# A change to a kernel

A Trainium2 kernel in Tile for eight cores. Each change is traced through the code before it is run; then its result is given, and at the end why.

## The inputs

From the reference program:

~~~python
D_MODEL = 1024
BATCH = 1
SEQ = 256
DEPTH = 2
D_MIX = D_MODEL
GLA_HEADS = 4
GLA_DV = D_MIX // 2 // GLA_HEADS
GLA_DK = GLA_DV // 2
GLA_RANK = 16
GLA_GATE_NORM = 16.0
HG_HEADS = 4
HG_DK = 128
HG_DV = D_MIX // 2 // HG_HEADS
CHUNK = 64
D_FF_DENSE = 2816
N_EXPERTS = 8
TOP_K = 2
D_FF_EXPERT = 3584
PLE_DIM = 256
EPS = 1e-6
HEAD_EPS = 1e-5
F_MIN = 1e-6
GLA_QK = GLA_HEADS * GLA_DK
GLA_V = GLA_HEADS * GLA_DV
HG_K = HG_HEADS * HG_DK
HG_V = HG_HEADS * HG_DV
IN_SPLIT_SIZES = (GLA_QK, GLA_QK, GLA_V, GLA_V, GLA_RANK, GLA_RANK,
                  HG_K, HG_K, HG_K, HG_V, HG_V)
D_IN_PROJ = sum(IN_SPLIT_SIZES)
kernel_name = "hybrid_gla_hgrn2_moe_bidir_encoder"
_drawn_inputs = setup_float32
def setup_float32(seed: int = 0) -> dict:
    key = jax.random.key(0)
    ks = jax.random.split(key, 24)
    f32 = jnp.float32
    def nrm(k, shape, fan_in):
        return jax.random.normal(k, shape, f32) * (fan_in ** -0.5)
    def gain(k, shape):
        return 1.0 + 0.05 * jax.random.normal(k, shape, f32)
    n_dense = (DEPTH + 1) // 2
    n_moe = DEPTH // 2
    return {
        "x": jax.random.normal(ks[0], (BATCH, SEQ, D_MODEL), f32),
        "p": jax.random.normal(ks[1], (DEPTH, BATCH, SEQ, PLE_DIM), f32),
        "w_in": nrm(ks[2], (DEPTH, D_MODEL, D_IN_PROJ), D_MODEL),
        "gla_wg2": nrm(ks[3], (DEPTH, 2, GLA_RANK, GLA_QK), GLA_RANK),
        "gla_bg": 0.1 * jax.random.normal(ks[4], (DEPTH, 2, GLA_QK), f32),
        "hg_lb_logits": jax.random.normal(ks[5], (DEPTH, 2, HG_K), f32),
        "gla_onorm": gain(ks[6], (DEPTH, GLA_DV)),
        "hg_onorm": gain(ks[7], (DEPTH, HG_DV)),
        "w_out": nrm(ks[8], (DEPTH, D_MIX, D_MODEL), D_MIX),
        "norm_mix": gain(ks[9], (DEPTH, D_MODEL)),
        "norm_ffn": gain(ks[10], (DEPTH, D_MODEL)),
        "w_dense_gate": nrm(ks[11], (n_dense, D_MODEL, D_FF_DENSE), D_MODEL),
        "w_dense_up": nrm(ks[12], (n_dense, D_MODEL, D_FF_DENSE), D_MODEL),
        "w_dense_down": nrm(ks[13], (n_dense, D_FF_DENSE, D_MODEL), D_FF_DENSE),
        "w_router": nrm(ks[14], (n_moe, D_MODEL, N_EXPERTS), D_MODEL),
        "w_exp_gate": nrm(ks[15], (n_moe, N_EXPERTS, D_MODEL, D_FF_EXPERT), D_MODEL),
        "w_exp_up": nrm(ks[16], (n_moe, N_EXPERTS, D_MODEL, D_FF_EXPERT), D_MODEL),
        "w_exp_down": nrm(ks[17], (n_moe, N_EXPERTS, D_FF_EXPERT, D_MODEL), D_FF_EXPERT),
        "w_ple_proj": nrm(ks[18], (DEPTH, PLE_DIM, D_MODEL), PLE_DIM),
        "w_ple_gate": nrm(ks[19], (DEPTH, D_MODEL, D_MODEL), D_MODEL),
        "norm_ple": gain(ks[20], (DEPTH, D_MODEL)),
        "norm_final": gain(ks[21], (D_MODEL,)),
    }
def setup_float32(seed=0):
    import zlib
    import numpy as np
    out = dict(_drawn_inputs(seed))
    spreads = {}
    factors = {}
    for name, (base, spread) in spreads.items():
        noise = np.random.default_rng([zlib.crc32(name.encode()), seed]).standard_normal(out[name].shape)
        drawn = base * np.exp(spread * noise) if base else spread * noise
        out[name] = __import__('jax').numpy.asarray(drawn.astype(out[name].dtype))
    for name, factor in factors.items():
        out[name] = (out[name] * factor).astype(out[name].dtype)
    return out
def setup_inputs():
    return {k: jnp.asarray(v).astype(jnp.bfloat16) for k, v in setup_float32(0).items()}
~~~

## The kernel

This version passes the check below. Parts that the changes do not touch are left out, as marked.

~~~python
import numpy as np
import concourse.bass as bass
from concourse import mybir
BF = mybir.dt.bfloat16
F32 = mybir.dt.float32
AF = mybir.ActivationFunctionType
ALU = mybir.AluOpType
EX = ("core_a", "core_b", "hbm")
GROUPS = [list(range(8))]
D = 1024
HALVES = (64, 32, 16, 8, 4)
def input_shard_spec():
# ... lines 13 to 42 left out
        on = np.ones((128, 128), np.float32)
# ... lines 44 to 46 left out
        out.append(np.concatenate(cols, axis=1))
    return np.stack(out)
def kernel(tc, ins, outs):
# ... lines 50 to 53 left out
    NPL = 16
# ... lines 55 to 69 left out
    ):
# ... lines 71 to 79 left out
        def issue(budget=1e9, after=None):
            while jobs and budget > 0.4:
                o, a = jobs.pop(0)
                budget -= cost(o)
                d = nc.sync.dma_start(out=o, in_=a)
                if after is not None:
                    tc.add_manual_dep(
                        d.ins, after.ins.name, mybir.DependencyInfo(mybir.DependencyClass.Sync, mybir.DependencyReason.DATA), reason="loads beside the exchange"
                    )
                    after = None
        sdma = nc.scalar.dma_start
        def yone():
# ... lines 92 to 100 stand in the diff
        nc.sync.dma_start(out=xt[:, 0, :], in_=ins["x"][0, 0:128, :])
        sdma(out=xt[:, 1, :], in_=ins["x"][0, 128:256, :])
        def load_win(l):
            w = wp.tile([128, 8, 784], BF, name="win", tag="win")
            src = ins["w_in"][l].rearrange("(k p) c -> p k c", p=128)
# ... lines 106 to 122 left out
        def load_square(name, l, tag):
            w = wp.tile([128, 8, 1024], BF, name=tag, tag=tag)
            src = ins[name][l].rearrange("(k p) c -> p k c", p=128)
# ... lines 126 to 132 left out
        idn = keep.tile([128, 128], BF, name="idn")
        sdma(out=idn[:], in_=eye[:, :])
        rows = keep.tile([128, 128], BF, name="rows")
        wide = keep.tile([128, 512], BF, name="wide")
# ... lines 137 to 149 left out
        dc = keep.tile([128, NPL, 128], BF, name="dc")
# ... lines 151 to 162 left out
        wr = keep.tile([128, 8, 8], BF, name="wr")
# ... lines 164 to 168 left out
        wout0 = load_square("w_out", 0, "wout")
        wdg = wp.tile([128, 8, 352], BF, name="wdg")
        dma(out=wdg[:], in_=ins["w_dense_gate"][0].rearrange("(k p) f -> p k f", p=128))
        wdu = wp.tile([128, 8, 352], BF, name="wdu")
        dma(out=wdu[:], in_=ins["w_dense_up"][0].rearrange("(k p) f -> p k f", p=128))
        wdd = wp.tile([128, 3, 1024], BF, name="wdd")
        dma(out=wdd[:, 0:2, :], in_=ins["w_dense_down"][0, 0:256, :].rearrange("(k p) c -> p k c", p=128))
        dma(out=wdd[0:96, 2, :], in_=ins["w_dense_down"][0, 256:352, :])
# ... lines 177 to 182 stand in the diff
        nc.vector.memset(onesv[:], 1.0 / 128)
        epsD = keep.tile([128, 1], F32, name="epsD")
        nc.vector.memset(epsD[:], 1e-6)
        epsH = keep.tile([128, 1], F32, name="epsH")
        nc.vector.memset(epsH[:], 1e-5)
        vecs = keep.tile([128, 128], F32, name="vecs")
        mixw = keep.tile([128, 16], F32, name="mixw")
        def warm(n):
# ... lines 191 to 196 stand in the diff
        nfin = vecs[:, 48:56]
        def rstd_of(ps, eps, dst, scale=1.0):
            nc.scalar.activation(dst, ps, AF.Ln, bias=eps, scale=scale)
            nc.scalar.activation(dst, dst, AF.Exp, scale=-0.5)
# ... lines 201 to 207 stand in the diff
        nc.vector.tensor_tensor_reduce(junk2[:], xt[:, 1, :], xt[:, 1, :], 1.0, 0.0, ALU.mult, ALU.add, ss[:, 1:2])
        rs = wk.tile([128, 2], F32, name="rs")
        rstd_of(ss[:], epsD[:], rs[:], scale=1.0 / 1024)
        nc.vector.tensor_copy(mixw[:], pt[:, 0:16])
        xs = wk2.tile([128, 2, 1024], BF, name="xs", tag="sm1")
        for j in range(2):
            nc.vector.tensor_scalar(xs[:, j, :], xt[:, j, :], rs[:, j : j + 1], None, ALU.mult)
        uT = wk.tile([128, 8, 256], BF, name="uT", tag="t4b")
# ... lines 216 to 223 left out
        hres = keep.tile([128, 8, 32], F32, name="hres")
        hf = hres[:].rearrange("p k t -> p (k t)")
# ... lines 226 to 239 left out
        def lower_bounds():
# ... lines 241 to 257 left out
            nc.vector.tensor_tensor(lbt[:, 3, :], lbt[:, 1, :], lbt[:, 2, :], ALU.mult)
        def local_norm(wvec, dst):
            sq = wk2.tile([128, 8, 32], BF, name="sq")
            nc.vector.tensor_tensor(sq[:], hres[:], hres[:], ALU.mult)
            p = one()
            for k in range(8):
                nc.tensor.matmul(p[:, 0:32], onesd[:], sq[:, k, :], start=k == 0, stop=k == 7)
            rr = wk2.tile([128, 32], F32, name="rr")
# ... lines 266 to 276 stand in the diff
            ph = one()
            for j in range(2):
                for k in range(8):
                    mm(ph[:, 128 * j : 128 * j + 128], u(k, j), win[:, k, 144:272], start=k == 0, stop=k == 7)
# ... lines 281 to 283 left out
            pga = one()
# ... lines 285 to 287 left out
            pk = one()
            for c, w0, sw in ((0, 16, 0), (128, 16, 1), (256, 80, 0)):
                for k in range(8):
                    for j in range(2):
                        mm(pk[64 * j : 64 * j + 64, c : c + 128], win[:, k, w0 : w0 + 64], u(k, 1 - j if sw else j), start=k == 0, stop=k == 7, tile_position=(0, 64 * j))
            gm = wk2.tile([128, 3, 128], F32, name="gm")
            nc.scalar.activation(gm[:, 1, :], ga, AF.Abs)
            nc.vector.tensor_scalar(gm[:, 0, :], ga, -460.0, 0.0, ALU.max, ALU.min)
            nc.scalar.activation(gm[:, 1, :], gm[:, 1, :], AF.Exp, scale=-1.0)
            nc.scalar.activation(gm[:, 2, :], gm[:, 1, :], AF.Ln, bias=1.0)
            gg = wk2.tile([128, 2, 64], BF, name="gg")
            nc.vector.tensor_tensor(gg[:].rearrange("p a b -> p (a b)"), gm[:, 0, :], gm[:, 2, :], ALU.subtract)
            zz = [wk.tile([128, 1024], F32, name=n, tag=n) for n in ("z", "e", "sg")]
# ... lines 301 to 307 stand in the diff
            if l == 0:
# ... lines 309 to 323 stand in the diff
                else:
                    mm(pes[0][:, 0:128], lw, dc[:, 1, :], start=True, stop=True, **pos)
                    mm(pes[0][:, 128:256], lw, dc[:, 0, :], start=True, stop=True, **pos)
                    mm(pes[0][:, 256:512], lw, dc[:, 3:5, :], start=True, stop=True, **pos)
                mm(pes[1], lw, dc[:, 5:9, :], start=True, stop=True, **pos)
# ... lines 329 to 341 stand in the diff
            b7 = [128, 7, 128]
# ... lines 343 to 372 stand in the diff
                sl = slice(128 * j, 128 * j + 128)
                nc.vector.tensor_tensor(qt2[:, j], ehg[j][:, 1:8, :], hq[:, sl].unsqueeze(1).to_broadcast(b7), ALU.mult)
                nc.vector.tensor_tensor(kt2[:, j], ehg[j][:, 0:7, :], hk[:, sl].unsqueeze(1).to_broadcast(b7), ALU.mult)
            pl = [(2, 1), (3, 2), (4, 3), (5, 4), (6, 5), (0, 6)]
            def scores(kx_, kk, qq, sm, j):
                p1 = one()
                p2 = one()
                mm(p2[:, 0:128], kx_, qq(0), start=True, stop=True)
                for i in range(2):
                    mm(p2[:, 128 + 128 * i : 256 + 128 * i], kk(pl[4 + i][0]), qq(pl[4 + i][1]), start=True, stop=True)
                for i in range(4):
                    mm(p1[:, 128 * i : 128 * i + 128], kk(pl[i][0]), qq(pl[i][1]), start=True, stop=True)
                raw = wk2.tile([128, 2, 128], BF, name="raw", bufs=2)
                nc.scalar.copy(raw[:].rearrange("p a b -> p (a b)"), p2[:, 128:384])
                nc.gpsimd.tensor_tensor(sm[:, j, 5:7, :], raw[:], dc[:, 13:15, :], ALU.mult)
                nc.scalar.activation(sm[:, j, 4, :], p2[:, 0:128], AF.Copy, scale=fwdcol if j else bwdcol)
                nc.vector.tensor_tensor(sm[:, j, 0:4, :], p1[:].rearrange("p (a b) -> p a b", b=128), dc[:, 9:13, :], ALU.mult)
                return p2
# ... lines 391 to 405 stand in the diff
            pv = one()
            for j in range(2):
                for k in range(8):
# ... lines 409 to 475 stand in the diff
            nc.vector.tensor_tensor(
                gz[:].rearrange("p (m t) -> p m t", t=32), pg[:, 0:256].rearrange("p (m t) -> p m t", t=32), rr[:].unsqueeze(1).to_broadcast([128, 8, 32]), ALU.mult
            )
            nc.scalar.activation(gz[:], gz[:], AF.Tanh, scale=0.5)
# ... lines 480 to 527 stand in the diff
            def load_unit(fp, tag=None):
                if tag == "dense":
                    t = [wp.tile([128, 2048], BF, name="u" + x, tag=x)[:] for x in ("wdg", "wdu", "wdd")]
                elif tag:
# ... lines 532 to 537 left out
                ed_ = t[2].rearrange("p (k c) -> p k c", c=1024)
                for t_, w_ in ((eg_, wge), (eu_, wue)):
                    for h in range(2):
                        dma(out=t_[:, 4 * h : 4 * h + 4, :], in_=w_[:, 4 * h : 4 * h + 4, 256 * fp : 256 * fp + 256])
# ... lines 542 to 547 stand in the diff
                    issue(7.9, sent)
                    own_tokens()
                else:
                    units.append(load_unit(5, "win"))
                    issue(7.4, sent)
            ple0 = []
# ... lines 554 to 556 left out
            vi = local_norm(nffn(0), v[:])
            win1 = load_win(1)
            def beside_v0():
# ... lines 560 to 606 stand in the diff
            units.append(load_unit(6, "wout"))
            for fp in range(7, 13):
# ... lines 609 to 637 stand in the diff
            for j in range(2):
                nc.vector.max(mx[:, j, :], lg[:, j, :])
            b28 = [128, 2, 8]
            nc.vector.tensor_tensor(ex[:, 0], lg[:], mx[:, :, 0:1].to_broadcast(b28), ALU.subtract)
# ... lines 642 to 648 stand in the diff
            nc.vector.tensor_tensor(ex[:, 1], ex[:, 1], sel[:].unsqueeze(1).to_broadcast(b28), ALU.mult)
            mown = sc[:, 2, :]
            nc.vector.reduce_sum(mown, ex[:, 1], axis=mybir.AxisListType.X)
            mbf = wk.tile([128, 2], BF, name="mbf")
            nc.vector.tensor_copy(mbf[:], mown)
            ppos = one()
# ... lines 655 to 659 left out
            pos = wk.tile([128, 4], F32, name="pos")
            nc.vector.tensor_copy(pos[:, 0:3], ppos[:, 0:3])
            cnt = wk.tile([128, 1], mybir.dt.int32, name="cnt")
            nc.vector.tensor_copy(cnt[:], pos[:, 2:3])
            gow = sc[:, 3, :]
            nc.vector.tensor_tensor(ex[:, 0], ex[:, 0], ex[:, 1], ALU.mult)
            nc.vector.reduce_sum(gow, ex[:, 0], axis=mybir.AxisListType.X)
# ... lines 667 to 673 stand in the diff
                sgt = wk.tile([128, 2, n], BF, name="sgt", tag="sgt")
                for j in range(2):
                    nc.vector.tensor_scalar(st[:, j, :], iot[:, i0 : i0 + n], pos[:, j : j + 1], mown[:, j : j + 1], ALU.is_equal, ALU.mult)
                vg = wk.tile([128, 8, n], BF, name="vg", tag="t2a")
                pvs = [one(), one()]
                for k in range(8):
                    for j in range(2):
                        mm(pvs[k // 4][:, 128 * (k % 4) : 128 * (k % 4) + n], vtok[:, j, 128 * k : 128 * k + 128], st[:, j, :], start=j == 0, stop=j == 1)
# ... lines 682 to 685 left out
                pg = one()
# ... lines 687 to 714 left out
                ys = wk.tile([128, 1024], BF, name="ys", tag="t4b")
                nc.scalar.copy(ys[0:n, 0:512], yp[0][0:n, :])
                nc.vector.tensor_copy(ys[0:n, 512:1024], yp[1][0:n, :])
                for mp in range(4):
                    pd = one()
# ... lines 720 to 733 stand in the diff
                u = load_unit(fp)
                issue()
                jobs.extend(kept)
# ... lines 737 to 739 left out
            prs = [ple_proj(1, ple1[1])]
            with tc.If(many > CAP):
                expert_pass(CAP, 128, reload)
# ... lines 743 to 758 stand in the diff
~~~

## The check

Each version is built for the chip and then run in the instruction-level simulator with its race detector on. The run must end, and the outputs must be finite and agree with the reference within bounds. A version can fail by a data race, a semaphore race, a deadlock, NaN or inf, wrong values, a read of memory that it has not written, or a refusal by the build. The simulator fills memory that was never written with NaN and refuses most reads of bytes that still belong to an earlier tile. Tile gives a tile its slot at its first write; tiles of one tag take their slots in the order in which the code first writes them, while other ready work may be reordered; a deadlock over slots is found when the kernel is built.

## Change 1, to the kernel above

~~~diff
--- before.py
+++ after.py
@@ -92,9 +92,10 @@
             return pp.tile([128, 512], F32, name="y", tag="y", bufs=2)
         def one():
             return pp.tile([128, 512], F32, name="b", tag="b", bufs=6)
-        recv_o = [keep.tile([128, 8, 3, 32], BF, name=f"recv_o{l}") for l in range(2)]
-        recv_v = [keep.tile([128, 8, 8, 32], BF, name="recv_v")] * 2
-        recv_p = [keep.tile([128, 8, 8, 32], BF, name="recv_p")] * 2
+        recv_a = [keep.tile([128, 8, 2, 32], BF, name=f"recv_a{l}") for l in range(2)]
+        recv_b = [keep.tile([128, 8, 32], BF, name=f"recv_b{l}") for l in range(2)]
+        recv_v = keep.tile([128, 8, 8, 32], BF, name="recv_v")
+        recv_p = [keep.tile([128, 8, 4, 32], BF, name=f"recv_p{h}") for h in range(2)]
         recv_u = keep.tile([128, 8, 8, 32], BF, name="recv_u")
         recv_f = recv_u[:].rearrange("p k r t -> p k (r t)")
         xt = wk2.tile([128, 2, 1024], BF, name="xt", tag="sm0")
@@ -177,6 +178,8 @@
         issue()
         ones = keep.tile([128, 128], BF, name="ones")
         nc.vector.memset(ones[:], 1.0)
+        zer = keep.tile([1, 128], BF, name="zer")
+        nc.vector.memset(zer[:], 0.0)
         onesd = keep.tile([128, 128], BF, name="onesd")
         nc.vector.memset(onesd[:], 1.0 / 1024)
         onesv = keep.tile([128, 128], BF, name="onesv")
@@ -191,6 +194,9 @@
             p = one()
             for i in range(n):
                 nc.tensor.matmul(p[:], onesd[:], wide[:], start=True, stop=True)
+        def opened(p, n):
+            nc.tensor.matmul(p[:, 0:n], zer[:], wide[0:1, 0:n], start=True, stop=False)
+            return p
         nmix = lambda l, k: mixw[:, 8 * l + k : 8 * l + k + 1]
         nffn = lambda l: vecs[:, 16 + 8 * l : 24 + 8 * l]
         nple = lambda l: vecs[:, 32 + 8 * l : 40 + 8 * l]
@@ -201,7 +207,7 @@
         ss = wk.tile([128, 2], F32, name="ss")
         junk = wk.tile([128, 1024], BF, name="junk", tag="t2a")
         junk2 = wk2.tile([128, 1024], BF, name="junk2", tag="sm1")
-        warm(13)
+        warm(9)
         pt = one()
         nc.tensor.matmul(pt[:, 0:16], rows[0:16, :], idn[0:16, 0:16], start=True, stop=True)
         nc.scalar.activation(junk[:], xt[:, 0, :], AF.Square, accum_out=ss[:, 0:1])
@@ -266,11 +272,14 @@
             rstd_of(p[:, 0:32], epsD[:], rr[:])
             hw = wk2.tile([128, 8, 32], F32, name="hw")
             nc.gpsimd.tensor_tensor(hw[:], hres[:], wvec.unsqueeze(2).to_broadcast([128, 8, 32]), ALU.mult)
-            return nc.vector.tensor_tensor(dst, hw[:], rr[:].unsqueeze(1).to_broadcast([128, 8, 32]), ALU.mult)
+            for h in range(2):
+                i = nc.vector.tensor_tensor(dst[:, 4 * h : 4 * h + 4], hw[:, 4 * h : 4 * h + 4], rr[:].unsqueeze(1).to_broadcast([128, 4, 32]), ALU.mult)
+            return i
         def mixer(l, u, win, g2, wout):
             mm = nc.tensor.matmul
             as3 = lambda a: a.rearrange("p (s t) -> p s t", t=32)
-            send = wk2.tile([128, 8, 3, 32], BF, name="send")
+            send_a = wk2.tile([128, 8, 2, 32], BF, name="send_a")
+            send_b = wk2.tile([128, 8, 32], BF, name="send_b")
             pa = one()
             for k in range(8):
                 mm(pa[0:16, 0:256], win[:, k, 0:16], u(k), start=k == 0, stop=k == 7)
@@ -301,7 +310,7 @@
             z, e, sg = zz
             gh = wk2.tile([128, 2, 128], BF, name="gh")
             ghf = gh[:].rearrange("p a b -> p (a b)")
-            t4 = slice(768, 1024)
+            t1, t2, t4 = slice(512, 768), slice(0, 512), slice(768, 1024)
             nc.vector.tensor_scalar(z[:, t4], ph[:, 0:256], -44.0, None, ALU.max)
             nc.scalar.activation(e[:, t4], z[:, t4], AF.Exp, scale=-1.0)
             nc.scalar.activation(sg[:, t4], e[:, t4], AF.Ln, bias=1.0)
@@ -309,15 +318,12 @@
                 nc.vector.tensor_scalar(ghf, sg[:, t4], -1.0, float(np.log(1e-6)), ALU.mult, ALU.max)
             else:
                 nc.scalar.activation(sg[:, t4], sg[:, t4], AF.Exp, scale=-1.0)
-            def forget_tail():
                 s3 = sg[:, t4].rearrange("p (a b) -> p a b", a=2)
                 nc.vector.tensor_tensor(s3, s3, lbt[:, 3:4, :].to_broadcast([128, 2, 128]), ALU.mult)
                 nc.vector.tensor_tensor(s3, s3, lbt[:, 2:3, :].to_broadcast([128, 2, 128]), ALU.add)
                 nc.vector.tensor_scalar(sg[:, t4], sg[:, t4], 1e-6, None, ALU.max)
-                nc.scalar.activation(ghf, sg[:, t4], AF.Ln)
             gkq = wk2.tile([128, 3, 128], BF, name="gkq")
-            nc.vector.tensor_copy(gkq[:, 0:2, :].rearrange("p a b -> p (a b)"), pk[:, 0:256])
-            nc.scalar.activation(gkq[:, 2, :], pk[:, 256:384], AF.Copy, scale=0.125)
+            nc.vector.tensor_copy(gkq[:].rearrange("p a b -> p (a b)"), pk[:, 0:384])
             def exps(pes, lw, j, pos):
                 if j == 0:
                     mm(pes[0], lw, dc[:, 1:5, :], start=True, stop=True, **pos)
@@ -329,13 +335,37 @@
             pe = [yone(), yone()]
             for j in range(2):
                 exps([p[64 * j : 64 * j + 64, :] for p in pe], gg[:, j, :], j, dict(tile_position=(0, 64 * j)))
+            px = one()
             for j in range(2):
-                mm(pk[64 * j : 64 * j + 64, 384:512], gg[:, 1 - j, :], dc[:, 0 if j == 0 else 2, :], start=True, stop=True, tile_position=(0, 64 * j))
+                mm(px[64 * j : 64 * j + 64, 0:128], gg[:, 1 - j, :], dc[:, 0 if j == 0 else 2, :], start=True, stop=True, tile_position=(0, 64 * j))
+            ehg = []
+            def hg_exps(j):
+                ps = [yone(), yone()] if j else [one(), one()]
+                exps([p[:] for p in ps], gh[:, j, :], j, {})
+                return ps
+            def hg_decays(ps):
+                eh = wk2.tile([128, 8, 128], BF, name="ee", bufs=3)
+                for i in range(2):
+                    nc.scalar.activation(eh[:, 4 * i : 4 * i + 4, :].rearrange("p a b -> p (a b)"), ps[i][:], AF.Exp)
+                ehg.append(eh)
+            if l == 0:
+                pe0 = hg_exps(0)
+            pf = one()
+            for o, c0 in ((0, 144), (256, 272)):
+                for k in range(8):
+                    mm(pf[:, o : o + 256], win[:, k, c0 : c0 + 128], u(k), start=k == 0, stop=k == 7)
+            pr = one()
+            for k in range(8):
+                mm(pr[:, 0:256], win[:, k, 656:784], u(k), start=k == 0, stop=k == 7)
             ee = wk2.tile([128, 8, 128], BF, name="ee", bufs=3)
             for i in range(2):
                 nc.scalar.activation(ee[:, 4 * i : 4 * i + 4, :].rearrange("p a b -> p (a b)"), pe[i][:], AF.Exp, scale=1.0 / 16)
+            if l:
+                nc.scalar.activation(ghf, sg[:, t4], AF.Ln)
+            else:
+                hg_decays(pe0)
             ex = wk2.tile([128, 128], BF, name="ex")
-            nc.scalar.activation(ex[:], pk[:, 384:512], AF.Exp, scale=1.0 / 16)
+            nc.scalar.activation(ex[:], px[:, 0:128], AF.Exp, scale=1.0 / 16)
             qt = wk2.tile([128, 1, 7, 128], BF, name="qt")
             kt = wk2.tile([128, 1, 7, 128], BF, name="kt")
             kx = wk2.tile([128, 128], BF, name="kx")
@@ -343,30 +373,25 @@
             nc.vector.tensor_tensor(qt[:, 0], ee[:, 1:8, :], gkq[:, 2:3, :].to_broadcast(b7), ALU.mult)
             nc.vector.tensor_tensor(kt[:, 0], ee[:, 0:7, :], gkq[:, 0:1, :].to_broadcast(b7), ALU.mult)
             nc.gpsimd.tensor_tensor(kx[:], ex[:], gkq[:, 1, :], ALU.mult)
-            pf = one()
-            for o, c0 in ((0, 144), (256, 272)):
-                for k in range(8):
-                    mm(pf[:, o : o + 256], win[:, k, c0 : c0 + 128], u(k), start=k == 0, stop=k == 7)
-            if l:
-                forget_tail()
             hq = wk2.tile([128, 256], BF, name="hq")
             hk = wk2.tile([128, 256], BF, name="hk")
-            t2 = slice(0, 512)
             nc.vector.tensor_scalar(z[:, t2], pf[:], -44.0, None, ALU.max)
-            nc.scalar.activation(e[:, t2], z[:, t2], AF.Exp, scale=-1.0)
-            nc.scalar.activation(sg[:, t2], e[:, t2], AF.Ln, bias=1.0)
-            nc.scalar.activation(sg[:, t2], sg[:, t2], AF.Exp, scale=-1.0)
+            nc.vector.tensor_scalar(z[:, t1], pr[:, 0:256], -44.0, None, ALU.max)
+            for t in (t2, t1):
+                nc.scalar.activation(e[:, t], z[:, t], AF.Exp, scale=-1.0)
+            for t in (t2, t1):
+                nc.scalar.activation(sg[:, t], e[:, t], AF.Ln, bias=1.0)
+            for t in (t2, t1):
+                nc.scalar.activation(sg[:, t], sg[:, t], AF.Exp, scale=-1.0)
             omlb = 1.0 if l == 0 else lbc[:, 3:4]
             nc.vector.scalar_tensor_tensor(hk[:], e[:, 0:256], omlb, sg[:, 0:256], ALU.mult, ALU.mult)
             nc.vector.scalar_tensor_tensor(hq[:], z[:, 256:512], 128.0**-0.5, sg[:, 256:512], ALU.mult, ALU.mult)
-            ehg = []
-            for j in range(2):
-                pe = [yone(), yone()] if j else [one(), one()]
-                exps([p[:] for p in pe], gh[:, j, :], j, {})
-                eh = wk2.tile([128, 8, 128], BF, name="ee", bufs=3)
-                for i in range(2):
-                    nc.scalar.activation(eh[:, 4 * i : 4 * i + 4, :].rearrange("p a b -> p (a b)"), pe[i][:], AF.Exp)
-                ehg.append(eh)
+            if l:
+                hg_decays(hg_exps(0))
+            hg_decays(hg_exps(1))
+            if l == 0:
+                head_gains()
+            nc.vector.scalar_tensor_tensor(send_a[:, :, 1, :], as3(z[:, t1]), wrow[l][:], as3(sg[:, t1]), ALU.mult, ALU.mult)
             qt2 = wk2.tile([128, 2, 7, 128], BF, name="qt2")
             kt2 = wk2.tile([128, 2, 7, 128], BF, name="kt2")
             def planes(j):
@@ -391,15 +416,14 @@
             def attend(kind, p2, sm, j):
                 vo = 128 * kind
                 o = p2[:, 384:512]
-                for i in range(7):
+                for i in (0, 1, 2, 3, 4, 5, 6):
                     mm(o, vv[:, 1 - j if i == 4 else j, vo : vo + 128], sm[:, j, i, :], start=i == 0, stop=i == 6)
-                return nc.scalar.copy(send[:, 4 * j : 4 * j + 4, kind, :], as3(o))
+                if kind:
+                    return nc.scalar.copy(send_b[:, 4 * j : 4 * j + 4, :], as3(o))
+                return nc.scalar.activation(send_a[:, 4 * j : 4 * j + 4, 0, :], as3(o), AF.Copy, scale=0.125)
             sm = [wk2.tile([128, 2, 7, 128], BF, name=f"sm{i}", tag=f"sm{i}") for i in range(2)]
             sg0 = lambda j: scores(kx[64 * j : 64 * j + 64, :], lambda i: kt[64 * j : 64 * j + 64, 0, i, :], lambda i: qt[64 * j : 64 * j + 64, 0, i, :], sm[0], j)
             sh0 = lambda j: scores(kt2[:, 1 - j, 1, :], lambda i: kt2[:, j, i, :], lambda i: qt2[:, j, i, :], sm[1], j)
-            t1 = slice(512, 768)
-            if l == 0:
-                head_gains()
             pg = [sg0(0), sg0(1)]
             planes(0)
             planes(1)
@@ -409,67 +433,67 @@
                     mm(pv[:, 256 * j : 256 * j + 256], u(k, j), win[:, k, 400:656], start=k == 0, stop=k == 7)
             vv = wk2.tile([128, 2, 256], BF, name="vv")
             nc.scalar.copy(vv[:].rearrange("p a b -> p (a b)"), pv[:])
-            pr = one()
-            for k in range(8):
-                mm(pr[:, 0:256], win[:, k, 656:784], u(k), start=k == 0, stop=k == 7)
-            nc.vector.tensor_scalar(z[:, t1], pr[:, 0:256], -44.0, None, ALU.max)
-            nc.scalar.activation(e[:, t1], z[:, t1], AF.Exp, scale=-1.0)
-            nc.scalar.activation(sg[:, t1], e[:, t1], AF.Ln, bias=1.0)
-            nc.scalar.activation(sg[:, t1], sg[:, t1], AF.Exp, scale=-1.0)
+            attend(0, pg[0], sm[0], 0)
+            sent = attend(0, pg[1], sm[0], 1)
+            cc.remote_dma_broadcast_einops(
+                recv_a[l][:].rearrange("p r a b -> p r (a b)"), send_a[:].rearrange("p r a b -> p r (a b)"), remote_sem=sem["o%da" % l], rearrange="R p S f -> S p R f"
+            )
             ph0 = sh0(0)
-            attend(0, pg[0], sm[0], 0)
-            attend(0, pg[1], sm[0], 1)
             ph1 = sh0(1)
-            nc.vector.scalar_tensor_tensor(send[:, :, 2, :], as3(z[:, t1]), wrow[l][:], as3(sg[:, t1]), ALU.mult, ALU.mult)
             attend(1, ph0, sm[1], 0)
             sent = attend(1, ph1, sm[1], 1)
-            cc.remote_dma_broadcast_einops(
-                recv_o[l][:].rearrange("p r a b -> p r (a b)"), send[:].rearrange("p r a b -> p r (a b)"), remote_sem=sem["o%d" % l], rearrange="R p S f -> S p R f"
-            )
+            cc.remote_dma_broadcast_einops(recv_b[l][:], send_b[:], remote_sem=sem["o%db" % l], rearrange="R p S f -> S p R f")
             after_send(l, sent)
-            cc.wait_inc(sem["o%d" % l], 16, acquire=[recv_o[l][:]])
-            rv = recv_o[l][:].rearrange("p (h d) k t -> p h d k t", d=2)
-            o = wk2.tile([128, 4, 2, 32], F32, name="osum")
-            arrived["o%d" % l] = nc.vector.tensor_tensor(o[:], rv[:, :, 0, 0:2, :], rv[:, :, 1, 0:2, :], ALU.add)
-            osq = wk2.tile([128, 256], BF, name="osq")
-            of = o[:].rearrange("p a b t -> p (a b t)")
-            nc.vector.tensor_tensor(osq[:], of, of, ALU.mult)
+            cc.wait_inc(sem["o%da" % l], 16, acquire=[recv_a[l][:]])
+            cc.wait_inc(sem["o%db" % l], 16, acquire=[recv_b[l][:]])
+            ra = recv_a[l][:].rearrange("p (h d) k t -> p h d k t", d=2)
+            rb = recv_b[l][:].rearrange("p (h d) t -> p h d t", d=2)
+            b4 = lambda a: a.rearrange("p (h t) -> p h t", t=32)
             pn = one()
-            mm(pn[:, 0:256], onesv[:], osq[:], start=True, stop=True)
-            rr = wk2.tile([128, 256], F32, name="rr2")
-            rstd_of(pn[:, 0:256], epsH[:], rr[:])
+            pm = opened(one(), 256)
+            ys = []
             for kind in range(2):
-                nc.vector.tensor_tensor(o[:, :, kind, :], o[:, :, kind, :], rv[:, :, kind, 2, :], ALU.mult)
-            y = wk2.tile([128, 4, 2, 32], BF, name="y")
-            nc.vector.tensor_tensor(y[:].rearrange("p a b t -> p (a b t)"), of, rr[:], ALU.mult)
-            pm = one()
-            for m in range(8):
-                for c in range(8):
-                    mm(pm[:, 32 * m : 32 * m + 32], wout[:, c, 128 * m : 128 * m + 128], y[:, c % 4, c // 4, :], start=c == 0, stop=c == 7)
+                o = wk2.tile([128, 128], F32, name=f"osum{kind}")
+                osq = wk2.tile([128, 128], BF, name=f"osq{kind}")
+                rr = wk2.tile([128, 128], F32, name=f"rro{kind}")
+                y = wk2.tile([128, 4, 32], BF, name=f"y{kind}")
+                o0, o1 = (rb[:, :, 0, :], rb[:, :, 1, :]) if kind else (ra[:, :, 0, 0, :], ra[:, :, 1, 0, :])
+                nc.vector.tensor_tensor(b4(o[:]), o0, o1, ALU.add)
+                nc.vector.tensor_tensor(osq[:], o[:], o[:], ALU.mult)
+                pnk = pn[:, 128 * kind : 128 * kind + 128]
+                mm(pnk, onesv[:], osq[:], start=True, stop=True)
+                rstd_of(pnk, epsH[:], rr[:])
+                nc.vector.tensor_tensor(b4(o[:]), b4(o[:]), ra[:, :, kind, 1, :], ALU.mult)
+                nc.vector.tensor_tensor(y[:].rearrange("p a t -> p (a t)"), o[:], rr[:], ALU.mult)
+                ys.append(y)
+            for c in range(8):
+                for m in range(8):
+                    mm(pm[:, 32 * m : 32 * m + 32], wout[:, c, 128 * m : 128 * m + 128], ys[c // 4][:, c % 4, :], start=False, stop=c + m == 14)
             nc.vector.tensor_tensor(hf, hf, pm[:, 0:256], ALU.add)
         def ple_proj(l, pj):
             pr = one()
             for m in range(8):
                 for c in range(2):
                     nc.tensor.matmul(pr[:, 32 * m : 32 * m + 32], pj[:, c, 128 * m : 128 * m + 128], pT[:, l, c, :], start=c == 0, stop=c == 1)
-            prs = wk2.tile([128, 256], F32, name="prs", tag="osum")
+            prs = wk2.tile([128, 256], F32, name="prs", tag="gm")
             nc.scalar.activation(prs[:], pr[:, 0:256], AF.Copy, scale=0.5)
             return prs
-        def ple(l, w, prs):
+        def ple(l, w, prs, pg):
             mm = nc.tensor.matmul
             u3 = wk2.tile([128, 8, 32], BF, name="u3")
-            nc.vector.tensor_tensor(u3[:], hres[:], nple(l).unsqueeze(2).to_broadcast([128, 8, 32]), ALU.mult)
             sq = wk2.tile([128, 8, 32], BF, name="sq")
-            nc.scalar.activation(sq[:], hres[:], AF.Square)
+            for h in range(2):
+                H = slice(4 * h, 4 * h + 4)
+                nc.vector.tensor_tensor(u3[:, H], hres[:, H], nple(l)[:, H].unsqueeze(2).to_broadcast([128, 4, 32]), ALU.mult)
+                nc.scalar.activation(sq[:, H], hres[:, H], AF.Square)
             ps = one()
-            pg = one()
             rr = wk2.tile([128, 32], F32, name="rr")
-            for m in range(8):
-                for c in range(8):
-                    mm(pg[:, 32 * m : 32 * m + 32], w[:, c, 128 * m : 128 * m + 128], u3[:, c, :], start=c == 0, stop=c == 7)
-                if m == 2:
+            for c in range(8):
+                if c == 4:
                     for k in range(8):
                         mm(ps[:, 0:32], onesd[:], sq[:, k, :], start=k == 0, stop=k == 7)
+                for m in range(8):
+                    mm(pg[:, 32 * m : 32 * m + 32], w[:, c, 128 * m : 128 * m + 128], u3[:, c, :], start=False, stop=c + m == 14)
             rstd_of(ps[:, 0:32], epsD[:], rr[:])
             nc.scalar.preload_act_table_set("silu_and_others")
             gz = wk2.tile([128, 256], F32, name="gz")
@@ -480,48 +504,55 @@
             nc.scalar.preload_act_table_set("natural_log_exp_and_others")
             nc.vector.scalar_tensor_tensor(gz[:], gz[:], 1.0, prs[:], ALU.add, ALU.mult)
             nc.vector.tensor_tensor(hf, hf, gz[:], ALU.add)
-        arrived = {}
-        def gather(dst, src, name, pat="R p f -> S p R f", between=None):
-            cc.remote_dma_broadcast_einops(dst, src, remote_sem=sem[name], repeat=pat)
+        def gather(dst, src, name, pat="R p k t -> S p k R t", between=None):
+            for h in range(2):
+                H = slice(4 * h, 4 * h + 4)
+                cc.remote_dma_broadcast_einops(dst[:, H], src[:, H], remote_sem=sem[name + "ab"[h]], repeat=pat)
             if between:
                 between()
-            cc.wait_inc(sem[name], 16, acquire=[dst])
+            for h in range(2):
+                cc.wait_inc(sem[name + "ab"[h]], 16, acquire=[dst[:, 4 * h : 4 * h + 4]])
         def glu(dst, pg, n, parts):
             eg = wk2.tile([128, 256], F32, name="eg", bufs=2)
             P = slice(0, parts)
             nc.scalar.activation(eg[P, 0:n], pg[P, 0, :], AF.Silu)
             return nc.vector.tensor_tensor(dst, eg[P, 0:n], pg[P, 1, :], ALU.mult)
-        def fold_partials(l, part, between=None):
-            cc.remote_dma_broadcast_einops(recv_p[l][:].rearrange("p r a b -> p r (a b)"), part, remote_sem=sem["p%d" % l], rearrange="R p S f -> S p R f")
-            if between:
-                between()
-            cc.wait_inc(sem["p%d" % l], 16, acquire=[recv_p[l][:]])
-            p = one()
+        def send_partials(l, part, h):
+            cc.remote_dma_broadcast_einops(
+                recv_p[h][:].rearrange("p r a b -> p r (a b)"), part[h].rearrange("p r a b -> p r (a b)"), remote_sem=sem["p%d%s" % (l, "ab"[h])], rearrange="R p S f -> S p R f"
+            )
+        def fold_partials(l):
             n = 5 if l else 8
-            for r in range(n, 8):
-                nc.vector.tensor_tensor(hf, hf, recv_p[l][:, r].rearrange("p a b -> p (a b)"), ALU.add)
-            for r in range(n):
-                arrived["p%d" % l] = nc.tensor.matmul(p[:, 0:256], idn[:], recv_p[l][:, r].rearrange("p a b -> p (a b)"), start=r == 0, stop=r == n - 1)
-            nc.vector.tensor_tensor(hf, hf, p[:, 0:256], ALU.add)
+            for h in range(2):
+                cc.wait_inc(sem["p%d%s" % (l, "ab"[h])], 16, acquire=[recv_p[h][:]])
+            for h in range(2):
+                p = one()
+                hh = hf[:, 128 * h : 128 * h + 128]
+                rp = lambda r: recv_p[h][:, r].rearrange("p a b -> p (a b)")
+                for r in range(n, 8):
+                    nc.vector.tensor_tensor(hh, hh, rp(r), ALU.add)
+                for r in range(n):
+                    nc.tensor.matmul(p[:, 0:128], idn[:], rp(r), start=r == 0, stop=r == n - 1)
+                nc.vector.tensor_tensor(hh, hh, p[:, 0:128], ALU.add)
         wrow = [keep.tile([128, 1], F32, name=f"wrow{l}") for l in range(2)]
         fwdcol = keep.tile([128, 1], F32, name="fwdcol")[:]
         bwdcol = keep.tile([128, 1], F32, name="bwdcol")[:]
+        idm = keep.tile([128, 32], F32, name="idm")
         def head_gains():
             pt = one()
             nc.tensor.matmul(pt[:, 0:128], rows[:], idn[:], start=True, stop=True)
             nc.vector.tensor_copy(vecs[:], pt[:, 0:128])
             nc.vector.tensor_copy(fwdcol, dc[:, 15, 0:1])
+            nc.vector.reduce_sum(idm[:], idn[:].rearrange("p (q t) -> p t q", t=32), axis=mybir.AxisListType.X)
             nc.vector.tensor_copy(bwdcol, dc[:, 15, 1:2])
             for l in range(2):
                 nc.vector.tensor_tensor(wrow[l][:], vecs[:, 56 + l : 57 + l], fwdcol, ALU.mult)
                 nc.vector.scalar_tensor_tensor(wrow[l][:], vecs[:, 58 + l : 59 + l], bwdcol, wrow[l][:], ALU.mult, ALU.add)
-        names = ["o0", "v0", "p0", "u", "o1", "v1", "p1", "f"]
-        shared = [recv_o[0][:], recv_o[1][:], recv_v[0][:], recv_p[0][:], recv_u[:]]
-        with tc.manual_schedule(engines={mybir.EngineType.SP, mybir.EngineType.Activation}), tc.collective(replica_groups=GROUPS, shared_outs=shared, sems=8) as cc:
+        names = [n + h for n in ("o0", "v0", "p0", "u", "o1", "v1", "p1", "f") for h in "ab"]
+        shared = [t[:] for t in recv_a + recv_b + recv_p + [recv_v, recv_u]]
+        with tc.manual_schedule(engines={mybir.EngineType.SP, mybir.EngineType.Activation, mybir.EngineType.PE}), tc.collective(replica_groups=GROUPS, shared_outs=shared, sems=16) as cc:
             sem = dict(zip(names, cc.sems))
-            flat = lambda a: a.rearrange("p a b -> p (a b)")
             flat2 = lambda a: a.rearrange("p a b -> p (a b)")
-            rall = lambda t: t[:].rearrange("p r a b -> p r (a b)")
             wge = ins["w_exp_gate"][0, 0].rearrange("(k p) f -> p k f", p=128)
             wue = ins["w_exp_up"][0, 0].rearrange("(k p) f -> p k f", p=128)
             wde = ins["w_exp_down"][0, 0].rearrange("(f p) c -> p f c", p=128)
@@ -542,6 +573,15 @@
                 for h in range(2):
                     dma(out=ed_[:, h, :], in_=wde[:, 2 * fp + h, :])
                 return eg_, eu_, ed_
+            def new_part():
+                both = wk2.tile([128, 2, 8, 4, 32], BF, name="part", tag="sm1")
+                return [both[:, h] for h in range(2)]
+            def store_part(part, mp, pd, add=False):
+                srcp = pd[:, 0:512].rearrange("p (m s t) -> p s m t", m=2, t=32)
+                dstp = part[mp // 2][:, :, 2 * (mp % 2) : 2 * (mp % 2) + 2, :]
+                if add:
+                    return nc.vector.tensor_tensor(dstp, dstp, srcp, ALU.add)
+                return (nc.vector.tensor_copy if mp % 2 else nc.scalar.copy)(dstp, srcp)
             def after_send(l, sent):
                 if l == 0:
                     ple0.extend(load_ple(0))
@@ -560,47 +600,53 @@
                 issue(12.4, vi)
                 lower_bounds()
                 nc.scalar.preload_act_table_set("silu_and_others")
-                warm(6)
-            gather(rall(recv_v[0]), flat(v[:]), "v0", between=beside_v0)
+                pgs.extend(opened(one(), 512)[:].rearrange("p (a b) -> p a b", a=2) for f in range(3))
+                pds.extend(opened(p, 512) for p in (one(), one(), one(), yone()))
+                warm(4)
+            pgs = []
+            pds = []
+            gather(recv_v[:], v[:], "v0", between=beside_v0)
             hid = wk.tile([128, 3, 256], BF, name="hid", tag="hid")
-            for f in range(3):
-                n = 128 if f < 2 else 96
-                pg = one()[:].rearrange("p (a b) -> p a b", a=2)
-                for i, w in enumerate((wdg, wdu)):
-                    for k in range(8):
-                        nc.tensor.matmul(pg[0:n, i, :], w[:, k, 128 * f : 128 * f + n], recv_v[0][:, :, k, :], start=k == 0, stop=k == 7)
-                glu(hid[0:n, f, :], pg, 256, n)
-            part = wk2.tile([128, 8, 8, 32], BF, name="part", tag="sm1")
+            for h in range(2):
+                for f in range(3):
+                    n = 128 if f < 2 else 96
+                    for i, w in enumerate((wdg, wdu)):
+                        for k in range(4 * h, 4 * h + 4):
+                            nc.tensor.matmul(pgs[f][0:n, i, :], w[:, k, 128 * f : 128 * f + n], flat2(recv_v[:, k]), start=False, stop=k == 7 and i == 1)
+                    if h:
+                        glu(hid[0:n, f, :], pgs[f], 256, n)
+            part = new_part()
+            for fs in ((0, 1), (2,)):
+                for mp in range(4):
+                    pd = pds[mp]
+                    for i in range(2):
+                        m = 2 * mp + i
+                        for f in fs:
+                            n = 128 if f < 2 else 96
+                            nc.tensor.matmul(pd[:, 256 * i : 256 * i + 256], wdd[0:n, f, 128 * m : 128 * m + 128], hid[0:n, f, :], start=False, stop=f == 2 and i == 1)
             for mp in range(4):
-                pd = one()
-                for i in range(2):
-                    m = 2 * mp + i
-                    for f in range(3):
-                        n = 128 if f < 2 else 96
-                        nc.tensor.matmul(pd[:, 256 * i : 256 * i + 256], wdd[0:n, f, 128 * m : 128 * m + 128], hid[0:n, f, :], start=f == 0, stop=f == 2)
-                srcp = pd[:, 0:512].rearrange("p (m s t) -> p s m t", m=2, t=32)
-                dstp = part[:, :, 2 * mp : 2 * mp + 2, :]
+                pi = store_part(part, mp, pds[mp])
                 if mp % 2:
-                    pi = nc.vector.tensor_copy(dstp, srcp)
-                else:
-                    nc.scalar.copy(dstp, srcp)
+                    send_partials(0, part, mp // 2)
             nc.scalar.preload_act_table_set("natural_log_exp_and_others")
             wout1 = load_square("w_out", 1, "wout")
             units.append(load_unit(0))
             def beside_p0():
-                issue(9.6, pi)
+                issue(10.8, pi)
                 prs.append(ple_proj(0, ple0[1]))
                 warm(5)
             prs = []
-            fold_partials(0, rall(part), beside_p0)
-            ple(0, ple0[0], prs[0])
+            beside_p0()
+            pgate = opened(one(), 256)
+            fold_partials(0)
+            ple(0, ple0[0], prs[0], pgate)
             u1 = wk2.tile([128, 8, 32], BF, name="u1")
             ui = local_norm(vecs[:, 8:16], u1[:])
             units.extend([load_unit(1), load_unit(2), load_unit(3, "dense"), load_unit(4, "wple")])
             def beside_u():
                 issue(18.3, ui)
                 warm(8)
-            gather(recv_u[:], u1[:], "u", "R p k t -> S p k R t", between=beside_u)
+            gather(recv_u[:], u1[:], "u", between=beside_u)
             mixer(1, lambda k, j=None: flat2(recv_u[:, k]) if j is None else flat2(recv_u[:, k])[:, 128 * j : 128 * j + 128], *win1, wout1)
             v = wk2.tile([128, 8, 32], BF, name="v")
             vi = local_norm(nffn(1), v[:])
@@ -609,29 +655,30 @@
                 units.append(load_unit(fp, {10: "dense", 11: "win", 12: "wout"}.get(fp)))
             def beside_v1():
                 issue(after=vi)
+                prts.append(opened(one(), 16))
                 warm(8)
-            gather(recv_v[1][:], v[:], "v1", "R p k t -> S p k R t", between=beside_v1)
-            vT = lambda k, j: flat2(recv_v[1][:, k])[:, 128 * j : 128 * j + 128]
-            prt = one()
-            for j in range(2):
-                for k in range(8):
-                    nc.tensor.matmul(prt[:, 8 * j : 8 * j + 8], vT(k, j), wr[:, k, :], start=k == 0, stop=k == 7)
+            prts = []
+            gather(recv_v[:], v[:], "v1", between=beside_v1)
+            prt = prts[0]
+            vT = lambda k, j: flat2(recv_v[:, k])[:, 128 * j : 128 * j + 128]
+            vtok = wk2.tile([128, 2, 1024], BF, name="vtok", tag="sm0")
+            tok_copies = []
+            for i in range(2):
+                for j in range(2):
+                    for k in range(4 * i, 4 * i + 4):
+                        nc.tensor.matmul(prt[:, 8 * j : 8 * j + 8], vT(k, j), wr[:, k, :], start=False, stop=k == 7 and j == 1)
+                for j in range(2):
+                    pv = one()
+                    for k in range(4):
+                        nc.tensor.matmul(pv[:, 128 * k : 128 * k + 128], vT(4 * i + k, j), idn[:], start=True, stop=True)
+                    tok_copies.append((vtok[:, j, 512 * i : 512 * i + 512], pv[:]))
+            for d_, s_ in tok_copies[0:2]:
+                nc.scalar.copy(d_, s_)
             units.append(load_unit(13))
             ple1 = load_ple(1)
             issue(4.77 + 4.6)
             lg = wk.tile([128, 2, 8], F32, name="lg")
             nc.vector.tensor_copy(lg[:].rearrange("p a b -> p (a b)"), prt[:, 0:16])
-            vtok = wk2.tile([128, 2, 1024], BF, name="vtok", tag="sm0")
-            tok_copies = []
-            for j in range(2):
-                for i in range(2):
-                    pv = one()
-                    for k in range(4):
-                        nc.tensor.matmul(pv[:, 128 * k : 128 * k + 128], vT(4 * i + k, j), idn[:], start=True, stop=True)
-                    if i + j:
-                        tok_copies.append((vtok[:, j, 512 * i : 512 * i + 512], pv[:]))
-                    else:
-                        nc.scalar.copy(vtok[:, j, 512 * i : 512 * i + 512], pv[:])
             mx = wk.tile([128, 2, 8], F32, name="mx")
             sc = wk.tile([128, 5, 2], F32, name="sc")
             ex = wk.tile([128, 2, 2, 8], F32, name="ex")
@@ -642,7 +689,7 @@
             nc.vector.tensor_tensor(sc[:, 0, :], mx[:, :, 1], mx[:, :, 0], ALU.subtract)
             nc.scalar.activation(ex[:, 0], ex[:, 0], AF.Exp)
             nc.scalar.activation(sc[:, 1, :], sc[:, 0, :], AF.Exp)
-            for d_, s_ in tok_copies:
+            for d_, s_ in tok_copies[2:]:
                 nc.scalar.copy(d_, s_)
             nc.scalar.preload_act_table_set("silu_and_others")
             nc.vector.tensor_tensor(ex[:, 1], lg[:], mx[:, :, 1:2].to_broadcast(b28), ALU.is_ge)
@@ -667,7 +714,7 @@
             nc.vector.tensor_scalar(sc[:, 1, :], sc[:, 1, :], 1.0, None, ALU.add)
             nc.vector.reciprocal(sc[:, 4, :], sc[:, 1, :])
             nc.vector.tensor_tensor(gow, gow, sc[:, 4, :], ALU.mult)
-            part = wk2.tile([128, 8, 8, 32], BF, name="part", tag="sm1")
+            part = new_part()
             def expert_pass(i0, n, get_unit):
                 mm = nc.tensor.matmul
                 st = wk.tile([128, 2, n], BF, name="st", tag="st")
@@ -720,14 +767,7 @@
                     for i in range(2):
                         m = 2 * mp + i
                         mm(pd[:, 256 * i : 256 * i + 256], ys[0:n, 128 * m : 128 * m + 128], gt[0:n, :], start=True, stop=True)
-                    srcp = pd[:, 0:512].rearrange("p (m s t) -> p s m t", m=2, t=32)
-                    dstp = part[:, :, 2 * mp : 2 * mp + 2, :]
-                    if i0:
-                        nc.vector.tensor_tensor(dstp, dstp, srcp, ALU.add)
-                    elif mp % 2:
-                        nc.vector.tensor_copy(dstp, srcp)
-                    else:
-                        nc.scalar.copy(dstp, srcp)
+                    store_part(part, mp, pd, i0 > 0)
             def reload(fp):
                 kept = jobs[:]
                 del jobs[:]
@@ -743,16 +783,36 @@
                 with tc.If(many > CAP + 128):
                     expert_pass(CAP + 128, 128 - CAP, reload)
             nc.scalar.preload_act_table_set("natural_log_exp_and_others")
-            fold_partials(1, rall(part), issue)
-            ple(1, ple1[0], prs[0])
-            fin = wk2.tile([128, 8, 32], BF, name="fin")
-            local_norm(nfin, fin[:])
+            for h in range(2):
+                send_partials(1, part, h)
+            issue()
+            pgate = opened(one(), 256)
+            fold_partials(1)
+            ple(1, ple1[0], prs[0], pgate)
+            hw = wk2.tile([128, 8, 32], BF, name="v")
+            nc.gpsimd.tensor_tensor(hw[:], hres[:], nfin.unsqueeze(2).to_broadcast([128, 8, 32]), ALU.mult)
+            sq = wk2.tile([128, 8, 32], BF, name="sq")
+            nc.vector.tensor_tensor(sq[:], hres[:], hres[:], ALU.mult)
+            ps = one()
+            for k in range(8):
+                nc.tensor.matmul(ps[:, 0:32], onesd[:], sq[:, k, :], start=k == 0, stop=k == 7)
+            rr = wk2.tile([128, 32], F32, name="rr")
+            rt = wk.tile([128, 1], F32, name="rt")
+            nc.vector.tensor_tensor_reduce(rr[:], ps[:, 0:32], idm[:], 1.0, 0.0, ALU.mult, ALU.add, rt[:])
+            rstd_of(rt[:], epsD[:], rt[:])
             pf = one()
             for k in range(8):
                 q = k // 2
-                nc.tensor.matmul(pf[32 * q : 32 * q + 32, 128 * (k % 2) : 128 * (k % 2) + 128], fin[:, k, :], idn[:], start=True, stop=True, tile_position=(0, 32 * q))
+                nc.tensor.matmul(pf[32 * q : 32 * q + 32, 128 * (k % 2) : 128 * (k % 2) + 128], hw[:, k, :], idn[:], start=True, stop=True, tile_position=(0, 32 * q))
             fo = wk2.tile([128, 256], BF, name="fo")
-            nc.vector.tensor_copy(fo[:], pf[:, 0:256])
-            gather(recv_f, fo[:], "f")
+            for h in range(2):
+                P = slice(64 * h, 64 * h + 64)
+                if h:
+                    nc.scalar.activation(fo[P, :], pf[P, 0:256], AF.Copy, scale=rt[P, 0:1])
+                else:
+                    nc.vector.tensor_scalar(fo[P, :], pf[P, 0:256], rt[P, 0:1], None, ALU.mult)
+                cc.remote_dma_broadcast_einops(recv_f[P], fo[P, :], remote_sem=sem["f" + "ab"[h]], repeat="R p f -> S p R f")
+            for h in range(2):
+                cc.wait_inc(sem["f" + "ab"[h]], 16, acquire=[recv_f[64 * h : 64 * h + 64]])
         for q in range(4):
             nc.sync.dma_start(out=out[0, :, 256 * q : 256 * q + 256].rearrange("(r t) c -> t r c", t=32), in_=recv_f[32 * q : 32 * q + 32])
~~~

### Trace

1. The diff, hunk by hunk.
 - Receive buffers: `recv_o` splits into `recv_a[l]` and `recv_b[l]`; `recv_v` becomes one tile; `recv_p` becomes two halves of [128,8,4,32].
 - `zer` and `opened(p, n)`: a K=1 zero matmul with `start=True, stop=False`. `warm(13)` becomes `warm(9)`.
 - `local_norm`: `dst` written in two halves.
 - Mixer: `send_a`/`send_b`; `px`, `pf`, `pr` and, for l=0, the decay exponentials of `hg_exps(0)` move earlier; the 0.125 moves from `gkq` to `attend`; two exchanges; per-kind norms; `pm` opened.
 - `ple`: takes an opened `pg`; `prs` uses tag `gm`.
 - `gather`, `send_partials`, `fold_partials`: halves, 16 semaphores. `idm` is new. PE joins `tc.manual_schedule`.
 - `new_part`, `store_part`; the dense FFN on opened `pgs` and `pds`; the router on an opened `prt`.
 - Tail: transpose before scaling, two `f` halves.

2. Receive layouts. `recv_v` is now [p, k, R, t], filled with "R p k t -> S p k R t"; `flat2(recv_v[:, k])` gives 256 columns in (R, t) order, the same order as the old `recv_v[0][:, :, k, :]`. `ra[:, :, kind, 1, :]` takes the gate from d=kind, as `rv[:, :, kind, 2, :]` did. For `part`, mp=0 fills half 0, m 0–1; mp=1 fills m 2–3; mp=2 and 3 fill half 1. In the fold, `hf[:, 128h:128h+128]` is k=4h..4h+3. The indices agree.

3. Semaphores. `names` gives 8×2 = 16 entries, matching `sems=16`. The keys "o0a", "p1b", "v0a", "ub" and "fb" all exist. Each takes one broadcast and one wait of 16, the amount one broadcast met before. Could one half's increments meet the other's wait? Each half has its own semaphore, so no.

4. Reuse of shared buffers across cores. A peer sends v1 into `recv_v` only after it has waited for both p0 halves. This core sends p0a after `store_part` for mp=0 and 1, whose matmuls read `hid` for f=0, 1, 2, and `hid` comes from every matmul over `recv_v`. p1 into `recv_p` follows v1 from this core, whose norm sums all of `hres` after both folds. `recv_f` over `recv_u` follows p1, which lies behind all of mixer 1. These close by data dependence.

5. The scale. `gkq[:, 2]` is no longer times 0.125, and `attend` with kind 0 uses `AF.Copy, scale=0.125`. All seven planes of `sm[0]` are linear in q, so the product is the same. Kind 1 takes its 128**-0.5 in `hq` as before.

6. Does `forget_tail`'s body still run only for l=1? Its lines now sit at the indentation of the `else:` branch; `lbt` is written by `lower_bounds()` in `beside_v0`, before mixer 1. Closed. `gh` for l=1 comes from `if l: nc.scalar.activation(ghf, ..., AF.Ln)`, ahead of `hg_exps(0)`.

7. Mixer PSUM slots, tag "b" with six. For l=0 the first writes run pa, ph, pga, pk, px, then the two tiles of `hg_exps(0)`, pf, pr. The seventh, eighth and ninth tiles need three slots, which pa, ph and pga can give; the readers of those (among them the `z[:, t4]` maximum, the `gm` operations) depend on no PE work after `pr`. `hg_exps(1)` takes y slots freed by the `ee` activations. In the scores, p2 and p1 for j=0 and 1 plus `pv` make five, and `attend` on `pg` precedes `sh0`. No cycle there. The three `ee` tiles are first written in the order they are used.

8. `opened`. `zer` is zero; `wide` is already read whole by `warm`. The lines that fill `wide` are left out, so its finiteness is not printed. The product writes zeros over n columns and sets the written bits, so later `start=False` matmuls add, as the Trainium skill's PSUM page states for accumulation flags. For f=2 only partitions 0–95 are added to and read. Values hold.

9. Slots at v0. The last calls in `beside_v0` are, in order:
 `pgs.extend(opened(one(), 512)[:]... for f in range(3))`
 `pds.extend(opened(p, 512) for p in (one(), one(), one(), yone()))`
 `warm(4)`
 The first writes take b1, b2, b3 for `pgs`, b4, b5, b6 for `pds[0..2]`, and one y slot for `pds[3]`. The tile call in `one()` says `tag="b", bufs=6`, so all six b slots are held. Then `warm` runs `p = one()` and matmuls into `p[:]`: a seventh b tile. Can a slot come free before it?

10. Releases. `pgs[f]` is last read by `glu(hid[0:n, f, :], pgs[f], 256, n)` under `if h:`. That needs the h=0 and h=1 gate and up matmuls, all traced after `gather`'s `between()`. `pds[mp]` is last read by `store_part`, after the down matmuls, which also come later. Earlier b tiles such as the norm's p free their slots to these six but add no seventh. So every release that could serve the warm tile follows a PE instruction written after `warm(4)`.

11. Could the scheduler place the gate matmuls ahead of the warm ones? Before this change PE was not in the manual set. The diff writes `tc.manual_schedule(engines={SP, Activation, PE})`, and the call to `gather(recv_v[:], ...)` is inside that block. PE is then to issue in code order: the warm matmul, waiting for a b slot, stands in front of the matmuls that would free one. The Trainium skill's TensorE page also has MATMULs keep program order in the array; only LDWEIGHTS is pulled ahead. That is a cycle: warm → slot → glu → gate matmul → warm. It needs no timing to occur, and a slot cycle is found at build.

12. Could `warm` share a held tile or use y? Its body is `p = one()`, and `one()` has tag "b"; the free y slot does not serve it. The old code had no such hold: `warm(6)` ran before any `pg = one()` of the dense part.

13. Other opened tiles. `prts` is one b tile beside `warm(8)`: two of six. `pgate` with the fold's two p tiles and ps stays below six. `pm` with `pn` is two. In `beside_p0`, `warm(5)` comes after all `store_part` reads are written, and those need only earlier PE work. None of these closes a cycle.

14. Tail. `idm[p, t]` is 1 where p%32 = t, so `rt` is the mean square of token p%32. `pf[32q+t, ...]` holds token t, so the per-partition scale is right. The new vector operation takes one PSUM input, `ps`, and `idm` from SBUF; the activation on partitions 64–127 takes `rt` on the same ones. The GpSimd operation writes SBUF only. Legal.

15. Weighing. Layouts, semaphores and scales close. The one fault is the seventh b tile in `beside_v0` while six opened tiles wait for later PE work on an engine held in code order. It is the same on every schedule that respects that order, and is met while building. The remaining doubt is how strictly the manual schedule binds PE. The forecast is a deadlock over PSUM slots.

Verdict before the run: it deadlocks (chance of passing: 12 in 100).

### Result

The version deadlocked.

~~~text
concourse.bass_interp.DeadlockException: Deadlock detected!
Tile b_758 (needed by I-759, InstMatmult from kernel.py::196) is waiting for a slot of tag 'b' (without tag= or offset=, a tile's tag is its name) of pool 'ps' (bufs=6); all of that tag's slots are held by b_744, b_746, b_748, b_750, b_751, b_752.
If the tiles on a line above must be live at the same time, raise bufs= for their tag or give some of them another tag.
Core 0, ins I-760, InstMatmult from kernel.py::196 deadlocked waiting for instruction I-759, InstMatmult from kernel.py::196 to start in instruction I-760
Core 0, ins I-761, InstMatmult from kernel.py::196 deadlocked waiting for instruction I-760, InstMatmult from kernel.py::196 to start in instruction I-761
Core 0, ins I-766, InstMatmult from kernel.py::615 deadlocked waiting for instruction I-762, InstMatmult from kernel.py::196 to start in instruction I-766
Core 0, ins I-767, InstMatmult from kernel.py::615 deadlocked waiting for instruction I-766, InstMatmult from kernel.py::615 to start in instruction I-767
Core 0, ins I-768, InstMatmult from kernel.py::615 deadlocked waiting for instruction I-767, InstMatmult from kernel.py::615 to start in instruction I-768
Core 0, ins I-771, InstMatmult from kernel.py::615 deadlocked waiting for instruction I-769, InstMatmult from kernels/tile_own_1
~~~

## Trying a fix

Steps 9 to 11 found it: b_758 is the seventh b tile, from `warm(4)` (line 196), while b_744 to b_752 are the six opened ones. Line 615's gate matmuls queue behind it. The repair must finish the warm tile before opening the six; no later `one()` precedes a release.

~~~diff
--- before.py
+++ after.py
@@ -601,7 +601,7 @@
                 lower_bounds()
                 nc.scalar.preload_act_table_set("silu_and_others")
+                warm(4)
                 pgs.extend(opened(one(), 512)[:].rearrange("p (a b) -> p a b", a=2) for f in range(3))
                 pds.extend(opened(p, 512) for p in (one(), one(), one(), yone()))
-                warm(4)
             pgs = []
             pds = []
~~~

The warm tile has no reader, so its slot is free after its fourth matmul, and the six opened tiles then fit bufs=6 exactly. The next b tile, in `ple_proj`, is written after the `glu` and `store_part` reads in code order. No space is added. What remains is a fault that the deadlock hid: a race over the halved exchanges, the accumulation flags of the opened tiles, or another slot wait in a left-out line. Chance of passing: 80 in 100.

The patched version stopped with an error in the simulator.

~~~text
concourse.bass_interp.WorkerFailure: Worker process crashed during simulation: 1 (exit code 1), 2 (exit code 1), 3 (exit code 1), 4 (exit code 1), 5 (exit code 1), 6 (exit code 1), 7 (exit code 1), 8 (exit code 1)
Worker 1 raised RuntimeError: I-899: start=True matmul into b_898 clears the has_written bits of its PSUM bank on partitions 0-127 while an accumulation group is still open there (no stop=True yet): that group's next start=False matmul would overwrite its partial sums instead of accumulating
(The other workers' errors are in this exception's `raised`, and on stderr.)
~~~

### A second try, on top of the first

The run shows the first fault gone and another that it hid. The message: I-899, a start=True matmul into b_898, clears a bank on partitions 0-127 where a group is still open. `opened` starts every `pgs` tile on 128 partitions, but for f=2 n is 96, so the matmul with `stop=k==7 and i==1` closes 0-95 only; 96-127 stay open for the bank's next user. Narrow columns are not the fault: `pm` stops over 32 columns, and b tiles after it reused its bank without complaint. The change's opener for f=2 sets it off. The repair must open only the partitions that the group writes and stops. `pds`, `prt`, `pm` and `pgate` end with 128-partition matmuls and need nothing.

~~~diff
--- before.py
+++ after.py
@@ -195,6 +195,6 @@
             for i in range(n):
                 nc.tensor.matmul(p[:], onesd[:], wide[:], start=True, stop=True)
-        def opened(p, n):
-            nc.tensor.matmul(p[:, 0:n], zer[:], wide[0:1, 0:n], start=True, stop=False)
+        def opened(p, n, parts=128):
+            nc.tensor.matmul(p[0:parts, 0:n], zer[:, 0:parts], wide[0:1, 0:n], start=True, stop=False)
             return p
         nmix = lambda l, k: mixw[:, 8 * l + k : 8 * l + k + 1]
@@ -602,5 +602,5 @@
                 nc.scalar.preload_act_table_set("silu_and_others")
                 warm(4)
-                pgs.extend(opened(one(), 512)[:].rearrange("p (a b) -> p a b", a=2) for f in range(3))
+                pgs.extend(opened(one(), 512, 96 if f == 2 else 128)[:].rearrange("p (a b) -> p a b", a=2) for f in range(3))
                 pds.extend(opened(p, 512) for p in (one(), one(), one(), yone()))
             pgs = []
~~~

For f=2 the opener now covers 0-95, three whole quadrants, exactly where the gate and up matmuls add, the last one stops, and `glu` reads; nothing reads 96-127 of that tile. The 96-column matmul has the output shape of its followers. No tile or slot is added. Later stretches, the second mixer, the router and the tail, have not yet been shown to run, so a race or a further group fault there remains the main risk. Chance of passing: 85 in 100.

The patched version passed the check.

The pass confirms both cures together; the second hunk had no run without the first, and the patched version was not run on a chip. No part of the change is given up. Two "must" clauses are too strong. "finish the warm tile before opening the six": finishing it before the sixth, or another tag with a free slot, would also do. "open only the partitions that the group writes and stops": a stopping matmul over all 128 would serve too. Not all b tiles after `pm` reused its bank: the six opened ones held every b bank at once, so one of them did. The opener for f=2 has only the partitions of its followers: it writes 512 columns, and each gate or up matmul 256.

## Why change 1 failed

The rule for slots is that a tile keeps its slot until its last use is done; it comes from the message and the tile's behaviour. Before the change `warm(6)` ran before any dense `pg` was opened, and PE was outside the manual set.

The second fault has its own rule. The simulator's error names no open group; that it is the one for f=2 comes from the code, and the pass of the second patch bears it out. In the simulator, for matmuls that cover whole quadrants as here, a group counts as open on every partition that its `start=True` matmul covered until a `stop=True` matmul covers them, and, as the message puts it, a new start may not clear the bits of its bank on partitions where a group is still open. Before the change each gate and up group started and stopped on the same `n` partitions.

The Trainium skill's PSUM page says that the flag for the last matmul has no observable effect on hardware. Nothing adds to or reads partitions 96 to 127 of the `pgs` tile for f=2, so clearing the bits there loses no sum on a chip. The second patch therefore only quiets the check; the first one removes the deadlock.

On a chip. The build stops while the instructions are being ordered, so no program exists and nothing reaches a chip.

The trace in hindsight. Steps 9 to 11 decided the deadlock, and the message confirms the wait for a slot and the order on PE; that the slots wait for `glu` and `store_part` comes from the code. This settles step 15's doubt, "how strictly the manual schedule binds PE".

Step 15's "The one fault is the seventh b tile" is wrong: the next run showed a second one. Step 8 had its fact in hand, "For f=2 only partitions 0–95 are added to and read", and judged the values, but did not compare the partitions that the opener starts with those that the last matmul stops. Step 1 is wrong on one detail that changes nothing: `px` is a new tile in place of `pk[:, 384:512]`, and its matmuls do not move earlier.

The failing build did not fully test steps 2 to 8 and 13 to 14. The patched version keeps their lines apart from the opening calls, so its pass supports them, except for the opening of all 128 partitions for f=2, which the simulator refused. Step 8's finiteness of `wide` rested on left-out lines, as it said.

To carry over. When accumulator tiles are opened early and an engine is put in code order, count, at each later first write, the new tile and the tiles of that tag still awaiting their last use, throwaway warm-up tiles included. If the count exceeds `bufs` and every release needs a later instruction on that engine, the order is a cycle. For the simulator's check, see also that the matmuls that stop a group together cover the partitions that its opener started.
